# A change to a kernel

A Trainium2 kernel in raw Bass. Each change is traced through the code before it is run; then its result is given, and at the end why.

## The inputs

From the reference program:

~~~python
D_MODEL = 1024
BATCH = 1
SEQ = 1024
DEPTH = 1
N_META = 16
EPS = 1e-6
MLA_HEADS = 8
Q_LORA_RANK = 384
KV_LORA_RANK = 256
QK_NOPE_DIM = 128
QK_ROPE_DIM = 64
V_HEAD_DIM = 128
MLA_WIDTH = MLA_HEADS * V_HEAD_DIM
ROPE_THETA = 10000.0
Q_BLOCK = 128
HGRN_KEY_DIM = 128
HGRN_HEADS = D_MODEL // HGRN_KEY_DIM
HGRN_VAL_DIM = D_MODEL // HGRN_HEADS
HGRN_K_WIDTH = HGRN_HEADS * HGRN_KEY_DIM
HGRN_V_WIDTH = HGRN_HEADS * HGRN_VAL_DIM
CHUNK = 64
SUB_CHUNK = 16
N_SUB = CHUNK // SUB_CHUNK
HGRN_PAD = CHUNK - N_META
D_FF = -(-8 * D_MODEL // (3 * 256)) * 256
IN_SIZES = [Q_LORA_RANK, KV_LORA_RANK, QK_ROPE_DIM,
            HGRN_K_WIDTH, HGRN_K_WIDTH, HGRN_K_WIDTH, HGRN_V_WIDTH, HGRN_V_WIDTH,
            D_MODEL, D_MODEL]
IN_WIDTH = int(sum(IN_SIZES))
IN_SPLIT = [int(v) for v in np.cumsum(IN_SIZES)[:-1]]
kernel_name = "hybrid_mla_hgrn2_gated_encoder"
_drawn_inputs = setup_inputs
def setup_inputs(seed: int = 0) -> dict:
    key = jax.random.key(seed)
    ks = jax.random.split(key, 20)
    f32 = jnp.float32
    nrm = lambda k, shape, fan_in: jax.random.normal(k, shape, f32) * fan_in ** -0.5
    gain = lambda k, shape: 1.0 + 0.02 * jax.random.normal(k, shape, f32)
    return {
        "x": jax.random.normal(ks[0], (BATCH, SEQ, D_MODEL), f32),
        "meta_tokens": jax.random.normal(ks[1], (N_META, D_MODEL), f32),
        "g_mix_pre": gain(ks[2], (DEPTH, D_MODEL)),
        "w_in": nrm(ks[3], (DEPTH, D_MODEL, IN_WIDTH), D_MODEL),
        "g_cq": gain(ks[4], (DEPTH, Q_LORA_RANK)),
        "g_ckv": gain(ks[5], (DEPTH, KV_LORA_RANK)),
        "w_uq": nrm(ks[6], (DEPTH, Q_LORA_RANK, MLA_HEADS * (QK_NOPE_DIM + QK_ROPE_DIM)), Q_LORA_RANK),
        "w_ukv": nrm(ks[7], (DEPTH, KV_LORA_RANK, MLA_HEADS * (QK_NOPE_DIM + V_HEAD_DIM)), KV_LORA_RANK),
        "lb_logits": 0.1 * jax.random.normal(ks[8], (DEPTH + 1, 2, HGRN_K_WIDTH), f32),
        "g_hgrn": gain(ks[9], (DEPTH, HGRN_VAL_DIM)),
        "w_o": nrm(ks[10], (DEPTH, D_MODEL, D_MODEL), D_MODEL),
        "g_mix_post": gain(ks[11], (DEPTH, D_MODEL)),
        "g_ffn_pre": gain(ks[12], (DEPTH, D_MODEL)),
        "w_gate": nrm(ks[13], (DEPTH, D_MODEL, D_FF), D_MODEL),
        "w_up": nrm(ks[14], (DEPTH, D_MODEL, D_FF), D_MODEL),
        "w_down": nrm(ks[15], (DEPTH, D_FF, D_MODEL), D_FF),
        "g_ffn_post": gain(ks[16], (DEPTH, D_MODEL)),
    }
def setup_inputs(seed=0):
    import zlib
    import numpy as np
    out = dict(_drawn_inputs(seed))
    spreads = {}
    factors = {'meta_tokens': 2.798,
     'g_cq': 8.0,
     'g_ckv': 8.0,
     'lb_logits': 22.475,
     'g_hgrn': 25.128,
     'g_mix_post': 3.428,
     'g_ffn_pre': 3.474,
     'g_ffn_post': 17.473}
    for name, (base, spread) in spreads.items():
        noise = np.random.default_rng([zlib.crc32(name.encode()), seed]).standard_normal(out[name].shape)
        drawn = base * np.exp(spread * noise) if base else spread * noise
        out[name] = __import__('jax').numpy.asarray(drawn.astype(out[name].dtype))
    for name, factor in factors.items():
        out[name] = (out[name] * factor).astype(out[name].dtype)
    return out
~~~

## The kernel

This version passes the check below. Parts that the changes do not touch are left out, as marked.

~~~python
from contextlib import ExitStack
import numpy as np
import concourse.bass as bass
from concourse import mybir
F32 = mybir.dt.float32
F32R = mybir.dt.float32r
U32 = mybir.dt.uint32
ACT = mybir.ActivationFunctionType
ALU = mybir.AluOpType
AX = mybir.AxisListType
P = 128
D = 1024
# ... lines 13 to 21 left out
Q_RANK, KV_RANK, ROPE = 384, 256, 64
# ... lines 23 to 26 left out
CH = 128
NCH = SEQ // CH
SUB = 32
QUARTER = D // 4
HALF = 512
GC = HALF // CH
# ... lines 33 to 44 left out
class Signal:
    def __init__(self, sem, per):
        self.sem, self.per = sem, per
    def wait(self, eng, at, k, lag=0):
        n = at.count(self.per, k, lag)
        if at.j is None and n <= 0:
            return
        assert at.j is not None or n > 0
# ... lines 53 to 57 left out
class Weights:
    def __init__(self, nc, t, sb):
        self.raw = sb("w_raw", [P, 2 * KT * P], F32)
        with ExitStack() as place:
            self.over_hi, self.over_lo = (place.enter_context(nc.sbuf_tensor(f"over_w_{n}", [P, 2 * KT * P], F32))
# ... lines 63 to 76 left out
def normalize_and_values(nc, t, hn_hi, hn_lo, weights):
    with ExitStack() as c:
        def sb(name, shape, dt=F32):
            return c.enter_context(nc.sbuf_tensor(name, shape, dt))
# ... lines 81 to 94 left out
        bank = [c.enter_context(nc.psum_tensor(f"n_bank{i}", [P, HALF], F32)) for i in range(BANKS)]
# ... lines 96 to 109 left out
        PIECE = [slice(i * KT // 2, (i + 1) * KT // 2) for i in range(2)]
        def pieces(part):
            return 2 if part == 0 else part + 2
        def tokens(tile):
            return slice(tile * P, min((tile + 1) * P, L))
        def place(n):
            if n < BANKS:
                return bank[n][:, 0:QUARTER]
            if n < UNITS:
                return bank[n - 2][:, QUARTER:2 * QUARTER]
            return bank[(n - UNITS) % BANKS][:, 0:QUARTER]
        with nc.Block() as block:
# ... lines 122 to 153 left out
            def _(act):
# ... lines 155 to 176 left out
                def evict(n):
# ... lines 178 to 182 left out
                    if part < 2:
                        act.activation(stage[n % 2][0:rows, :], place(n)[0:rows, :], ACT.Copy,
                                       scale=token_rs[0:rows, 2 * tile:2 * tile + 1]).then_inc(v_copied, 1)
                    else:
                        act.copy(stage[n % 2][0:rows, :], place(n)[0:rows, :]).then_inc(v_copied, 1)
# ... lines 188 to 241 left out
            def _(dve):
# ... lines 243 to 272 left out
                for tile in range(UNITS):
                    at = tokens(tile)
                    dve.wait_ge(v_done, UNITS + tile + 1)
                    dve.tensor_tensor(X[:, :, at], X[:, :, at],
                                      rs[:, at].unsqueeze(1).to_broadcast([P, KT, at.stop - at.start]), ALU.mult
                                      ).then_inc(scaled, 1)
                    dve.wait_ge(hn_hi_done, tile + 1)
                    dve.tensor_tensor(hn_lo[:, :, at], X[:, :, at], hn_hi[:, :, at].bitcast(F32), ALU.subtract
# ... lines 281 to 305 left out
            def _(pe):
                def step(n, k):
# ... lines 308 to 310 left out
                    return three(pe, place(n), left["hi"], left["lo"], vw_hi[part % 2][:, k, :],
# ... lines 312 to 362 left out
        self.after = [sum(len(x) for x in chunks[:s + 1]) for s in range(6)]
# ... lines 364 to 382 left out
DVE_STEPS = [("weight", 1), ("queries", 0), ("keys", 0), ("gates", 0), ("sums", 0), ("ends_subtract", 0),
             ("sums", 1), ("ends_multiply", 0), ("ends_subtract", 1), ("keys", 1), ("weight", 2),
# ... lines 385 to 393 left out
def hgrn_heads(nc, t, hn_hi, hn_lo, weights):
    with ExitStack() as c:
        def sb(name, shape, dt=F32):
            return c.enter_context(nc.sbuf_tensor(name, shape, dt))
# ... lines 398 to 407 left out
        scores, diagonal = sb("scores", [P, GC, P]), sb("diagonal", [P, GC, P])
# ... lines 409 to 415 left out
        bank = [c.enter_context(nc.psum_tensor(f"h_bank{i}", [P, HALF], F32)) for i in range(8)]
        ends_bank, in_bank, o_bank, u_bank = bank[4:8]
# ... lines 418 to 432 left out
        zeroed, masks_filled, masks_made = t.sem("zeroed"), t.sem("masks_filled"), t.sem("masks_made")
# ... lines 434 to 446 left out
        def place(dd, name, g=0):
            a = {"q64": 0, "k64": 256, "q128": 512, "k128": 768, "q32": 1024, "k32": 1536, "q0": 2048 + g * HALF}[name]
            n = 256 if name in ("q64", "k64", "q128", "k128") else HALF
            return factor[dd][:, a:a + n]
        def in_time(dd, ap):
            return ap if dd == FWD else ap[:, ::-1]
        with nc.Block() as block:
# ... lines 454 to 488 left out
            def _(pool):
                pool.memset(scan_mask[:], 1).then_inc(masks_filled, 1)
                pool.wait_ge(masks_filled, 1)
                pool.memset(scan_mask[:, ::CH], 0).then_inc(masks_made, 1)
                pool.memset(diagonal[:], 0.0).then_inc(zeroed, 1)
                pool.memset(state[BWD][:, NCH - 1, :], 0.0).then_inc(zeroed, 1)
            @block.scalar
            def _(act):
# ... lines 497 to 510 left out
                def ends_act(h, dd):
                    ends_dif.wait(act, h, dd + 1)
                    edge = cum[dd][:, CH - 1:SEQ:CH] if dd == FWD else cum[dd][:, 0:SEQ:CH]
                    act.activation(decay[dd][:], edge, ACT.Exp).then_inc(ends_exp.sem, 1)
                    act.activation(ends[dd], ends[dd], ACT.Exp).then_inc(ends_exp.sem, 1)
                def ends_copy(h, i):
# ... lines 517 to 521 left out
                    act.copy(ends_t[dd][:, g * GC:(g + 1) * GC, :],
                             ends_bank[:].rearrange("p (u d) -> p u d", u=GC)).then_inc(ends_copied.sem, 1)
                def factors_act(h, i):
# ... lines 525 to 528 left out
                    act.activation(place(dd, "q32"), sub[dd][:, lo:lo + HALF], ACT.Exp)
                    act.activation(place(dd, "k32"), sub[dd][:, lo:lo + HALF], ACT.Exp, scale=-1.0)
                    act.activation(place(dd, "q0", g), cum[dd][:, lo:lo + HALF], ACT.Exp).then_inc(fac_exp.sem, 1)
# ... lines 532 to 582 left out
            def _(dve):
                def keys(h, dd):
# ... lines 585 to 588 left out
                def queries(h, _):
# ... lines 590 to 603 left out
                def ends_subtract(h, dd):
# ... lines 605 to 608 left out
                    edge = b[:, :, CH - 1:CH] if dd == FWD else b[:, :, 0:1]
# ... lines 610 to 612 left out
                    dve.tensor_tensor(ends[dd][:, 0:SEQ].rearrange("p (c l) -> p c l", c=NCH),
                                      edge.to_broadcast([P, NCH, CH]), b, ALU.subtract).then_inc(ends_dif.sem, 1)
# ... lines 615 to 618 left out
                def factors_subtract(h, i):
# ... lines 620 to 626 left out
                    for span, names in ((64, ("q64", "k64")), (128, ("q128", "k128"))):
                        n = HALF // span
                        refs = middle(dd, lo, span).to_broadcast([P, n, span // 2])
                        dve.tensor_tensor(place(dd, names[0]).rearrange("p (n l) -> p n l", n=n),
                                          spans(cum[dd], lo, n, span, dd == FWD), refs, ALU.subtract)
                        dve.tensor_tensor(place(dd, names[1]).rearrange("p (n l) -> p n l", n=n), refs,
                                          spans(cum[dd], lo, n, span, dd == BWD), ALU.subtract)
                    n = HALF // SUB
                    dve.tensor_tensor(sub[dd][:, lo:lo + HALF].rearrange("p (n l) -> p n l", n=n),
                                      cum[dd][:, lo:lo + HALF].rearrange("p (n l) -> p n l", n=n),
                                      middle(dd, lo, SUB).to_broadcast([P, n, SUB]), ALU.subtract
                                      ).then_inc(fac_dif.sem, 1)
                def middle(dd, lo, span):
                    b = cum[dd][:, lo:lo + HALF].rearrange("p (n l) -> p n l", n=HALF // span)
                    ref = span // 2 - 1 if dd == FWD else span // 2
                    return b[:, :, ref:ref + 1]
                def factors_multiply(h, i):
                    dd, g = GROUPS[i]
                    lo = g * HALF
                    fac_exp.wait(dve, h, i + 1)
                    q_done.wait(dve, h, 1)
                    for span in (64, 128):
                        n = HALF // span
                        for name, src, second in ((f"q{span}", q, dd == FWD), (f"k{span}", key[dd], dd == BWD)):
                            dst = place(dd, name).rearrange("p (n l) -> p n l", n=n)
                            dve.tensor_tensor(dst, dst, spans(src, lo, n, span, second), ALU.mult)
                    for name, src in (("q0", q), ("q32", q), ("k32", key[dd])):
                        at = place(dd, name, g)
                        last = dve.tensor_tensor(at, at, src[:, lo:lo + HALF], ALU.mult)
                    last.then_inc(fac_done.sem, 1)
                def states(h, i):
                    u_done.wait(dve, h, i + 1)
                    o_done.wait(dve, h, 2, lag=1)
                    if i == 0:
                        dve.tensor_copy(state[FWD][:, 0, :], u_bank[:, 0:P]).then_inc(state_done.sem, 1)
                        return
                    dd, g = TURNS[i - 1]
                    us = range(GC) if dd == FWD else range(GC - 1, -1, -1)
                    event = STATE_AFTER[i - 1]
                    for u in us:
                        ch = g * GC + u
                        to = ch + 1 if dd == FWD else ch - 1
                        if not 0 <= to < NCH:
                            continue
                        if not (dd == BWD and ch == NCH - 1):
                            state_done.wait(dve, h, event)
                        dve.scalar_tensor_tensor(out=state[dd][:, to, :], in0=state[dd][:, ch, :],
                                                 scalar=decay[dd][:, ch:ch + 1], in1=u_bank[:, u * P:(u + 1) * P],
                                                 op0=ALU.mult, op1=ALU.add).then_inc(state_done.sem, 1)
                        event += 1
                    assert event == STATE_AFTER[i]
                def keep(h, i):
                    dd, g = GROUPS[i]
                    if g == 0:
                        o_done.wait(dve, h, 2, lag=1)
                    else:
                        o_done.wait(dve, h, 1)
                    in_done.wait(dve, h, i + 1)
                    kept.wait(dve, h, *((i, 0) if i else (4, 1)))
                    if dd == BWD:
                        scores_done.wait(dve, h, *((1, 0) if g else (2, 1)))
                    dve.memset(waited[:], 0.0)
                    src = in_bank[:].rearrange("p (u t) -> p u t", u=GC)
                    last = keep_where("mask_f" if dd == FWD else "mask_b", scores, src)
                    if dd == BWD:
                        last = keep_where("ident", diagonal, src)
                    last.then_inc(kept.sem, 1)
                    if dd == BWD:
                        kept.wait(dve, h, i + 1)
                        dve.tensor_tensor(scores[:], scores[:], diagonal[:], ALU.add).then_inc(scores_done.sem, 1)
                def keep_where(mask, dst, src):
                    mask = t.const(mask).bitcast(U32)
                    return dve.copy_predicated(dst[:], mask.unsqueeze(1).to_broadcast([P, GC, P]), src)
                def output(h, g):
                    rs_done.wait(dve, h, 2 * g + 2)
                    if g:
                        r_out.wait(dve, h, 16)
                    else:
                        r_out.wait(dve, h, 32, lag=1)
                    dve.tensor_tensor(r[:], o_bank[:], rs[:], ALU.mult).then_inc(r_done.sem, 1)
                    r_done.wait(dve, h, 2 * g + 1)
                    dve.tensor_tensor(r[:], r[:], gate[:, g * HALF:(g + 1) * HALF], ALU.mult
                                      ).then_inc(r_done.sem, 1)
                dve.wait_ge(masks_made, 1)
                dve.wait_ge(zeroed, 2)
                def weight_lo(p, s):
                    w_hi_done.wait(dve, p, s + 1)
                    dve.tensor_tensor(w_lo[s % 2][:], w_raw[s % 2][:], w_hi[s % 2][:].bitcast(F32),
                                      ALU.subtract).then_inc(w_lo_done.sem, 1)
                steps = {"keys": keys, "queries": queries, "gates": gates, "sums": sums, "ends_subtract": ends_subtract, "ends_multiply": ends_multiply,
                         "factors_subtract": factors_subtract, "factors_multiply": factors_multiply,
                         "states": states, "keep": keep, "output": output}
                def both(p, h):
                    for name, i in DVE_STEPS:
                        if name == "weight":
                            if more(p, i):
                                weight_lo(p, i)
                        elif h is not None:
                            steps[name](h, i)
                iterations(dve, both)
            @block.tensor
            def _(pe):
                def turn(h, i):
                    if i == 0:
                        ends_done.wait(pe, h, 1)
                        ends_copied.wait(pe, h, 5, lag=1)
                        pe.matmul(ends_bank[0:META, 0:P], ends[FWD][:, SEQ:L], t.const("ident"), start=True,
                                  stop=True).then_inc(ends_turned.sem, 1)
                        return
                    dd, g = TURNS[i - 1]
                    ends_done.wait(pe, h, dd + 1)
                    ends_copied.wait(pe, h, i)
                    for u in range(GC):
                        a = (g * GC + u) * CH
                        last = pe.transpose(ends_bank[:, u * P:(u + 1) * P], ends[dd][:, a:a + CH],
                                            t.const("ident"))
                    last.then_inc(ends_turned.sem, 1)
                def updates(h, i):
                    ends_copied.wait(pe, h, i + 1)
                    if i == 0:
                        v_in.wait(pe, h, 32)
                        rs_done.wait(pe, h, 4, lag=1)
                        pe.matmul(u_bank[:, 0:P], ends_meta_t[:], values[0:META, TT, :], start=True,
                                  stop=True).then_inc(u_done.sem, 1)
                        return
                    dd, g = TURNS[i - 1]
                    state_done.wait(pe, h, STATE_AFTER[i - 1])
                    for u in range(GC):
                        ch = g * GC + u
                        last = pe.matmul(u_bank[:, u * P:(u + 1) * P], ends_t[dd][:, ch, :], values[:, ch, :],
                                         start=True, stop=True)
                    last.then_inc(u_done.sem, 1)
                def inside(h, i):
                    dd, g = GROUPS[i]
                    fac_done.wait(pe, h, i + 1)
                    if i:
# ... lines 763 to 772 stand in the diff
                            u, at = n * span // CH * CH, n * span % CH
# ... lines 774 to 782 stand in the diff
                    state_done.wait(pe, h, 15)
                    if g:
                        r_done.wait(pe, h, 1)
                    else:
                        r_done.wait(pe, h, 3, lag=1)
                    for u in range(GC):
                        ch, a = g * GC + u, slice(u * CH, (u + 1) * CH)
                        pe.matmul(o_bank[:, a], values[:, ch, :], scores[:, u, :], start=True, stop=False)
                        for dd in (FWD, BWD):
                            last = pe.matmul(o_bank[:, a], state[dd][:, ch, :], place(dd, "q0", g)[:, a],
                                             start=False, stop=(dd == BWD))
                    last.then_inc(o_done.sem, 1)
                def norm_sum(h, g):
                    o_squared.wait(pe, h, g + 1)
                    if g:
                        rs_done.wait(pe, h, 1)
                    pe.matmul(u_bank[:], t.const("ones"), square[:], start=True, stop=True
                              ).then_inc(o_summed.sem, 1)
                def project(p, h, s):
                    made = projections(p)
                    w_lo_done.wait(pe, p, s + 1)
                    for i, (a, w) in enumerate(made.chunks[s]):
                        e = made.first(s) + i
                        same = [x for x in range(e) if made.banks[x] == made.banks[e]]
                        if same:
                            proj_copied.wait(pe, p, same[-1] + 1)
                        else:
                            last_use = max(x for x in range(N_PROJ) if OF_HEAD.banks[x] == made.banks[e])
                            proj_copied.wait(pe, p, last_use + 1, lag=1)
                        out = bank[made.banks[e]][:, 0:w]
                        for k in range(KT):
                            last = three(pe, out, w_hi[s % 2][:, k, :], w_lo[s % 2][:, k, :], hn_hi[:, k, a:a + w],
                                         hn_lo[:, k, a:a + w], k == 0, k == KT - 1)
                            if k == KT - 1:
                                last.then_inc(proj_done.sem, 1)
                            if h is not None:
                                for at, name, j in PE_STEPS:
                                    if at == e * KT + k:
                                        steps[name](h, j)
                steps = {"turn": turn, "updates": updates, "inside": inside, "outputs": outputs,
                         "norm_sum": norm_sum}
                def both(p, h):
                    if h is not None and h.j is None and h.base == 0:
                        pe.wait_ge(zeroed, 2)
                    for s in range(6):
                        project(p, h, s)
                iterations(pe, both)
def dram_head(x, i):
    return x[bass.ds(i, 1)].rearrange("a p n -> (a p) n")
def dram_block(x, i):
    return x[bass.ds(i, 1)].rearrange("a p k m -> (a p) k m")
LK = (TT + 1) * P
TAIL = HALF // 2
HEAD = L - TAIL
KEYS = [(0, 384), (384, HEAD - 384), (HEAD, TAIL)]
def key_at(a, w):
    a += LP - L if a >= HEAD else 0
    return slice(a, a + w)
STAGES = 3
class Latents:
    def __init__(self, t, weights, memory, semaphores):
        def sb(name, shape, dt=F32):
            return memory.enter_context(t.nc.sbuf_tensor(name, shape, dt))
        def signal(name, per):
            return Signal(semaphores.enter_context(t.nc.semaphore(name)), per)
        self.mixed_first = sb("mixed_first", [P, KT, HALF])
        with ExitStack() as place:
            self.mixed_parts = {x: place.enter_context(t.nc.sbuf_tensor(f"mixed_first_{x}", [P, KT, HALF], F32R))
                                for x in ("hi", "lo")}
        self.parts = {(n, x): sb(f"{n}_{x}", [P, k, w], F32R)
                      for n, k, w in (("cq", QT, SEQ), ("ckv", KVT, LK)) for x in ("hi", "lo")}
        self.kr = sb("kr_pair", [P, LP], F32R)
        self.table = sb("rope_table", [P, LP])[:, 0:L]
        self.values_out = [semaphores.enter_context(t.nc.semaphore(f"mv_out{i}")) for i in range(STAGES)]
        self.weights = (*(x[0] for x in weights.blocks()),
                        signal("aw_in", 16), signal("aw_hi_done", 1), signal("aw_lo_done", 1))
def latents(nc, t, lat):
    with ExitStack() as c:
        def sb(name, shape, dt=F32):
            return c.enter_context(nc.sbuf_tensor(name, shape, dt))
        stage = [sb(f"mv_stage{i}", [P, HALF]) for i in range(STAGES)]
        w_raw = [sb(f"lw_raw{i}", [P, KVT, HALF]) for i in range(2)]
        w_hi = [sb(f"lw_hi{i}", [P, KVT, HALF], F32R) for i in range(2)]
        w_lo = [sb(f"lw_lo{i}", [P, KVT, HALF], F32R) for i in range(2)]
        aw_raw, aw_hi, aw_lo, aw_in, aw_hi_done, aw_lo_done = lat.weights
        TILES = [("ckv", 0), ("ckv", 1), ("cq", 0), ("cq", 1), ("cq", 2)]
        width = {"ckv": L, "cq": SEQ, "kr": L}
        chunks = {"ckv": CHUNKS3, "cq": CHUNKS2}
        raw = {x: t.raw[:, s * L:s * L + width[x[0]]] for s, x in enumerate(LATENTS)}
        square = {x: sb(f"l_square_{x[0]}{x[1]}", [P, width[x[0]]]) for x in TILES}
        rs = {n: sb(f"rs_{n}", [P, width[n]]) for n in ("ckv", "cq")}
        hi, lo = ({n: lat.parts[n, x] for n in ("ckv", "cq")} for x in ("hi", "lo"))
        turned = sb("kr_turned", [P, L])
        bank = [c.enter_context(nc.psum_tensor(f"l_bank{i}", [P, HALF], F32)) for i in range(8)]
        sum_banks = {"cq": bank[3:5], "ckv": bank[5:8]}
        sem = t.sem
        w_in, table_in = [sem(f"lw_in{i}") for i in range(2)], sem("table_in")
        w_hi_done, w_lo_done = sem("lw_hi_done"), sem("lw_lo_done")
        squared = {x: sem(f"squared_{x[0]}{x[1]}") for x in TILES}
        summed = {n: sem(f"summed_{n}") for n in rs}
        rs_done = {n: sem(f"rs_done_{n}") for n in rs}
        scaled, hi_done, lo_done = ([{n: sem(f"{e}_{n}") for n in width} for e in ("scaled", "hi_done", "lo_done")])
        turned_done, folded, padded = sem("kr_turned_done"), sem("kr_folded"), sem("latents_padded")
        v_done, v_copied = sem("mv_done"), sem("mv_copied")
        v_out = lat.values_out
        units = [(half, tile) for half in range(2) for tile in range(TT + 1)]
        BY_DVE = [("ckv", 1), ("cq", 2)]
        with nc.Block() as block:
            @block.sync
            def _(sp):
                sp.dma_start(w_raw[0][:], t.d["w_v"][0]).then_inc(w_in[0], 16)
                sp.dma_start(lat.table[:], t.d["rope"]).then_inc(table_in, 16)
                sp.dma_start(w_raw[1][:], t.d["w_v"][1]).then_inc(w_in[1], 16)
                sp.dma_start(aw_raw[:], t.d["w_head"][0]).then_inc(aw_in.sem, 16)
                for n, (half, tile) in enumerate(units):
                    rows = P if tile < TT else META
                    sp.wait_ge(v_copied, n + 1)
                    sp.dma_start(t.d_mv[0:rows, tile, half * HALF:(half + 1) * HALF],
                                 stage[n % STAGES][0:rows, :]).then_inc(v_out[n % STAGES], 16)
            @block.gpsimd
            def _(pool):
                for part in (hi["ckv"], lo["ckv"]):
                    pool.memset(part[:, :, L:].bitcast(F32), 0.0).then_inc(padded, 1)
                for b in range(2):
                    pool.wait_ge(w_hi_done, b + 1)
                    pool.tensor_tensor(w_lo[b][:], w_raw[b][:], w_hi[b][:].bitcast(F32),
                                       ALU.subtract).then_inc(w_lo_done, 1)
# ... lines 910 to 958 left out
            def _(dve):
# ... lines 960 to 973 left out
                for x, (a, w) in enumerate(KEYS):
                    dve.wait_ge(hi_done["kr"], x + 1)
                    low = slice(P - ROPE, P)
# ... lines 977 to 979 left out
            def _(pe):
# ... lines 981 to 994 left out
                for u, (half, tile) in enumerate(units):
                    if tile == 0:
                        pe.wait_ge(w_lo_done, half + 1)
                    if u >= 3:
                        pe.wait_ge(v_copied, u - 2)
                    cols = slice(tile * P, (tile + 1) * P)
                    for k in range(KVT):
                        last = three(pe, bank[5 + u % 3][:], hi["ckv"][:, k, cols], lo["ckv"][:, k, cols],
                                     w_hi[half][:, k, :], w_lo[half][:, k, :], k == 0, k == KVT - 1)
                    last.then_inc(v_done, 1)
def attention_heads(nc, t, weights, lat, used):
    with ExitStack() as c:
        def sb(name, shape, dt=F32):
            return c.enter_context(nc.sbuf_tensor(name, shape, dt))
# ... lines 1009 to 1035 left out
        bank = [c.enter_context(nc.psum_tensor(f"a_bank{i}", [P, HALF], F32)) for i in range(4)]
# ... lines 1037 to 1072 left out
        with nc.Block() as block:
            @block.sync
            def _(sp):
                for s in used:
                    sp.sem_clear(s)
                def both(p, h):
# ... lines 1079 to 1089 left out
                    if h is not None:
                        hh = h.index()
                        for i in range(2):
                            mix_done.wait(sp, h, i + 1, lag=1)
                            cols = slice(i * HALF, (i + 1) * HALF)
# ... lines 1095 to 1105 left out
            def _(pool):
# ... lines 1107 to 1110 left out
                for half in range(2):
                    pool.memset(q_rope["lo", half][ROPE:P, :].bitcast(F32), 0.0).then_inc(cleared, 1)
                pool.wait_ge(cleared, 4)
                def weights(at, k):
                    w_hi_done.wait(pool, at, k)
# ... lines 1116 to 1137 left out
            def _(act):
                def weights(at, k):
                    w_in.wait(act, at, 16 * k)
                    piece_done.wait(act, at, NP_ * (k - 1))
                    act.copy(w_hi[:], w_raw[:]).then_inc(w_hi_done.sem, 1)
                def piece(p, i):
# ... lines 1144 to 1150 left out
                    half = int(name[-1])
                    s_done.wait(act, p, (half + 1) * QS, lag=1)
                    piece_done.wait(act, p, i + 1)
                    act.copy(q_nope["hi", half][:], src).then_inc(piece_hi.sem, 1)
                def fold_high(p, half):
                    fold_done.wait(act, p, half + 1)
                    act.copy(q_rope["hi", half][:], o_bank[:]).then_inc(fold_hi.sem, 1)
# ... lines 1158 to 1209 left out
                def begin(p):
# ... lines 1211 to 1213 left out
                    for half in range(2):
                        fold_high(p, half)
# ... lines 1216 to 1226 left out
            def _(dve):
                def piece(p, i):
# ... lines 1229 to 1237 left out
                    half = int(name[-1])
                    if name.startswith("nope"):
                        dve.tensor_tensor(q_nope["lo", half][:], src, q_nope["hi", half][:].bitcast(F32),
                                          ALU.subtract).then_inc(piece_read.sem, 1)
                    else:
                        piece_done.wait(dve, p, i + 1)
                        fold_done.wait(dve, p, half)
                        dve.tensor_tensor(q_turned[:], src, table[:, a:a + w],
                                          ALU.mult).then_inc(piece_read.sem, 1)
                def fold_low(p, half):
                    fold_hi.wait(dve, p, half + 1)
                    dve.tensor_tensor(q_rope["lo", half][0:ROPE, :], o_bank[0:ROPE, :],
                                      q_rope["hi", half][0:ROPE, :].bitcast(F32), ALU.subtract
# ... lines 1251 to 1257 left out
                def find_shift(nxt, j):
                    x, i = nxt
                    e = i * QS + j
                    col = slice(j, j + 1)
# ... lines 1262 to 1268 left out
                def normalize(nxt, j):
                    x, i = nxt
                    e = i * QS + j
                    col = slice(j, j + 1)
# ... lines 1273 to 1344 left out
            def _(pe):
# ... lines 1346 to 1365 left out
                def fold(p, half, cur):
                    piece_read.wait(pe, p, 5 + 2 * half)
                    fold_lo.wait(pe, p, half)
# ... lines 1369 to 1373 left out
                def nope_terms(nxt, j, out, a, w):
                    x, i = nxt
                    par = x.base % 2
                    qs = slice(j * P, (j + 1) * P)
                    for n, (q, k) in enumerate((("hi", "hi"), ("hi", "lo"), ("lo", "hi"))):
                        pe.matmul(out, q_nope[q, i][:, qs], k_nope[k, par][:, key_at(a, w)], start=(n == 0), stop=False)
                def rope_terms(nxt, j, out, a, w):
                    x, i = nxt
                    qs = slice(j * P, (j + 1) * P)
# ... lines 1383 to 1478 left out
def output_and_ffn(nc, t, weights, mixed_first, mixed_out, last_mixed, last_rec):
    with ExitStack() as c:
        def sb(name, shape, dt=F32):
            return c.enter_context(nc.sbuf_tensor(name, shape, dt))
        def shared(*tensors):
            with ExitStack() as place:
                return [place.enter_context(nc.sbuf_tensor(n, shape, dt)) for n, shape, dt in tensors]
        MP_ = KT // 2
# ... lines 1487 to 1511 left out
        bank = [c.enter_context(nc.psum_tensor(f"f_bank{i}", [P, HALF], F32)) for i in range(8)]
# ... lines 1513 to 1520 left out
        K1, K2 = slice(0, MP_), slice(MP_, KT)
# ... lines 1522 to 1530 left out
        def hidden(x, s, f):
# ... lines 1532 to 1537 left out
            place, first = [(in_first, 0), (t_parts, T2), (in_first, MP_), (t_parts, T1), (t_parts, T3),
                            (in_second, MP_), (t_parts, T4)][p // 4]
            if place is t_parts:
                return t_parts[x][:, first, p % 4, :]
            return place[x][:, first + p % 4, :]
# ... lines 1543 to 1583 left out
        zeroed, summed, rs_done = sem("sum_zeroed"), sem("f_summed"), sem("f_rs_done")
# ... lines 1585 to 1588 left out
        result_banks, in_bank = bank[2:6], sem("result_in_bank")
# ... lines 1590 to 1609 left out
        with nc.Block() as block:
            @block.sync
            def _(sp):
# ... lines 1613 to 1638 left out
                def store_pair(pair, i):
                    f, half = ((0, 0), (1, 1), (0, 1), (1, 0))[i]
                    sp.wait_ge(pair_prod, at_pair(pair, i) + 1)
                    sp.dma_start(t.d_hidden[half, :, DIRECT + 2 * pair + f, :], hid[i % 2]).then_inc(hid_out[i % 2], 16)
                def load_hidden(s, g):
# ... lines 1644 to 1655 left out
                    place = (four(0), over_hi, over_lo, four(1), four(0))[g] if s == 0 else four((1, 0, 2, 3, 1, 0)[g])
                    sp.dma_start(place[:, 0:len(fs), :], t.d_hidden[s, :, fs.start:fs.stop, :]
# ... lines 1658 to 1780 left out
            def _(act):
# ... lines 1782 to 1878 left out
                def copy_last(i):
                    act.wait_ge(in_bank, i + 1)
# ... lines 1881 to 2014 left out
            def _(dve):
# ... lines 2016 to 2075 left out
                def pair_silu_of(mat, i):
                    at = at_pair(mat // 2, i) + 1
                    dve.wait_ge(pair_sig, at)
                    dve.tensor_tensor(hid[i % 2], hid[i % 2], gate_block[i % 2], ALU.mult).then_inc(pair_silu, 1)
                    dve.wait_ge(pair_silu, at)
# ... lines 2081 to 2097 left out
                def clear_sum(s):
                    if s:
                        dve.wait_ge(summed, 1)
                    dve.memset(sq_sum[:], 0.0).then_inc(zeroed, 1)
                    dve.wait_ge(zeroed, s + 1)
# ... lines 2103 to 2283 left out
            def _(pe):
# ... lines 2285 to 2378 left out
                def result_to_bank(i):
                    pe.wait_ge(f_scaled, KT + BY_PE[i] + 1)
                    pe.matmul(result_banks[i][:], t.const("ident"), y[1][:, BY_PE[i], :], start=False, stop=True
                              ).then_inc(in_bank, 1)
# ... lines 2383 to 2434 left out
def bass_hybrid_encoder_layer(nc, d, out):
    with ExitStack() as ctx:
# ... lines 2437 to 2452 left out
        ctx.enter_context(nc.sbuf_tensor("to_row", [P, 40], F32))
        weights = Weights(nc, t, lambda name, shape, dt: ctx.enter_context(nc.sbuf_tensor(name, shape, dt)))
        with nc.sbuf_tensor("raw", [P, RAW], F32) as raw:
            t.raw = raw
            with nc.sbuf_tensor("hn_hi", [P, KT, LP], F32R) as hi, nc.sbuf_tensor("hn_lo", [P, KT, LP], F32R) as lo, \
                    nc.sbuf_tensor("values_h", [P, TT + 1, P], F32) as t.values_h:
# ... lines 2459 to 2472 left out
def lay_out(x, meta_tokens, g_mix_pre, w_in, g_cq, g_ckv, w_uq, w_ukv, lb_logits, g_hgrn, w_o, g_mix_post,
# ... lines 2474 to 2478 left out
    at = np.cumsum([0, Q_RANK, KV_RANK, ROPE] + [D] * 7)
    col = dict(zip(["cq", "ckv", "kr", "q", "ff", "fb", "hi", "hg", "ga", "gh"], at))
# ... lines 2481 to 2521 left out
~~~

## The check

Each version is built for the chip and then run in the instruction-level simulator with its race detector on. The run must end, and the outputs must be finite and agree with the reference within bounds. A version can fail by a data race, a semaphore race, a deadlock, NaN or inf, wrong values, a read of memory that it has not written, or a refusal by the build. The simulator fills memory that was never written with NaN and refuses most reads of bytes that still belong to an earlier tile.

## Change 1, to the kernel above

~~~diff
--- before.py
+++ after.py
@@ -763,10 +763,6 @@
                         kept.wait(pe, h, i)
                     else:
                         kept.wait(pe, h, 4, lag=1)
-                    for u in range(GC):
-                        a = slice(u * CH, (u + 1) * CH)
-                        pe.matmul(in_bank[:, a], place(dd, "k32")[:, a], place(dd, "q32")[:, a], start=True,
-                                  stop=True)
                     for span in (128, 64):
                         half = span // 2
                         for n in range(HALF // span):
@@ -774,9 +770,13 @@
                             keys = at + (0 if dd == FWD else half)
                             queries = u + at + (half if dd == FWD else 0)
                             b = slice(n * half, (n + 1) * half)
-                            last = pe.matmul(in_bank[keys:keys + half, queries:queries + half],
-                                             place(dd, f"k{span}")[:, b], place(dd, f"q{span}")[:, b],
-                                             start=True, stop=True)
+                            pe.matmul(in_bank[keys:keys + half, queries:queries + half],
+                                      place(dd, f"k{span}")[:, b], place(dd, f"q{span}")[:, b],
+                                      start=True, stop=True)
+                    for n in range(HALF // SUB):
+                        at, b = n * SUB % CH, slice(n * SUB, (n + 1) * SUB)
+                        last = pe.matmul(in_bank[at:at + SUB, b], place(dd, "k32")[:, b], place(dd, "q32")[:, b],
+                                         start=True, stop=True)
                     last.then_inc(in_done.sem, 1)
                 def outputs(h, g):
                     scores_done.wait(pe, h, g + 1)
~~~

### Trace

**Step 1. The diff, hunk by hunk (all inside `inside(h, i)` on TensorE).**
- Hunk 1, removal: the loop over `u` of four matmuls `in_bank[:, a]`, each 128 partitions × 128 columns, from `place(dd, "k32")` and `place(dd, "q32")`, is gone. It held no wait and no increment.
- Hunk 2, first part: the span-128 and span-64 matmuls into `in_bank[keys:keys + half, queries:queries + half]` stay; only `last =` is dropped.
- Hunk 2, addition: `HALF // SUB` = 16 matmuls `in_bank[at:at + SUB, b]`, 32 × 32 each, with `start=True, stop=True`; `last.then_inc(in_done.sem, 1)` now sits on the sixteenth.

**Step 2. What the old code wrote.** `in_bank` is `[P, HALF]` = 128 × 512 fp32, one bank. The removed loop ran u = 0..3 over columns 0:128, 128:256, 256:384, 384:512, all 128 partitions. Every byte of the bank was written in every `inside` call, and the span matmuls then overwrote part of it.

**Step 3. What the new code writes, forward direction.** Coordinates are (partitions, columns), with 32-blocks (r, c) inside one chunk of 128 columns.
- Span 128, half 64, n = 0: `u, at` = 0, 0; keys 0, queries 64; written (0:64, 64:128). n = 3: (0:64, 448:512). Blocks r 0–1, c 2–3.
- Span 64, half 32, n = 0: (0:32, 32:64), block (0,1). n = 1: u = 0, at = 64; (64:96, 96:128), block (2,3). n = 7: u = 384, at = 64; (64:96, 480:512).
- New loop, n = 0: (0:32, 0:32). n = 3: at = 96, (96:128, 96:128). n = 5: at = 32, (32:64, 160:192). n = 15: (96:128, 480:512). Blocks (0,0) to (3,3).

The total per chunk is 4 + 2 + 4 = 10 of 16 blocks: the diagonal and everything above it. The six blocks with r > c are not written in a forward call.

**Step 4. Backward direction.** Span 128: keys 64, queries u, giving (64:128, u:u+64), blocks r 2–3, c 0–1. Span 64, n = 0: (32:64, 0:32), block (1,0); n = 1: (96:128, 64:96), block (3,2). With the diagonal this is the lower ten; the six blocks with r < c are untouched. No new block overlaps a span block, so the changed order of the writes alters no value.

**Step 5. Are the kept values the same?** The old element at partition p, column j of chunk u was the contraction of `k32` column u·128 + p with `q32` column u·128 + j. The new block n uses slice `b` = n·32:(n+1)·32 of both, lands at partitions n·32 mod 128 and columns `b`: the same products. All off-diagonal blocks of the needed triangle came from the span matmuls before as well. Each matmul has `start=True`; the Trainium skill, "PSUM — Partial Sum Buffer", states that such a matmul clears the written-bits of the bank and quadrants, not the data, and overwrites its own elements. Nothing accumulates in `in_bank`, so earlier blocks keep their numbers. The needed triangle is numerically unchanged.

**Step 6. Who reads `in_bank`, and over what range?** `keep` builds `src = in_bank[:].rearrange("p (u t) -> p u t", u=GC)` and issues `dve.copy_predicated(dst[:], mask.unsqueeze(1).to_broadcast([P, GC, P]), src)`. The source pattern is the whole bank, 128 × 512, whatever the mask selects. Question: is all of it written before the first `keep`?

**Step 7. The first trip.** `h_bank1`-style tensors are allocated in `hgrn_heads` as `nc.psum_tensor(f"h_bank{i}", ...)`, and `in_bank` is `bank[5]`, named `h_bank5`. Among the printed lines the only writer under the name `in_bank` is `inside`. `project` writes `bank[made.banks[e]]`; the list of banks is left out, but its reuse waits count only `proj_copied`, never `kept`, which fits banks 0–3 and not bank 5. `GROUPS` is left out too; both cases are traced.
- First group forward: head 0, i = 0, `in_done` reaches 1, `keep` reads (32:64, 0:32), (64:128, 0:64), (96:128, 64:96) and their copies in the other three chunks, none written.
- First group backward: the six upper blocks per chunk are read unwritten in the same way.

Either way 6 × 32 × 32 × 4 = 24,576 of 65,536 elements in the source have no writer under `h_bank5`. The earlier phase `normalize_and_values` used PSUM tensors `n_bank{i}`, so those bytes are either never written or still belong to that earlier tensor. The simulator refuses a read of the latter. The removed loop was the write that covered them, and nothing replaces it. This holds on every schedule.

**Step 8. Would NaN travel onward instead?** The masks' contents are left out. If `mask_f` selects the upper triangle, the predicated copy discards the unwritten blocks, and `ident` selects only the diagonal. `scores` then receives written values only, so the fault lies in the read itself rather than in the outputs. From the first call of the opposite direction on, the whole bank has been written once, and later reads find stale but owned data under the mask.

**Step 9. Semaphores.** `in_done` still gets one increment per call, matching `in_done.wait(dve, h, i + 1)`. The Trainium skill, "TensorE: Matmul & The Clock Gate", states that matmuls start and end in program order, so the increment on n = 15 covers all 28 matmuls. The waits `fac_done.wait(pe, h, i + 1)` and `kept.wait(pe, h, i)` or `kept.wait(pe, h, 4, lag=1)` precede the first matmul, which is now a span-128 one; VectorE's previous read of the bank is finished by then. Counts and order are intact, with no new cycle.

**Step 10. Legality and bank conflicts of the new matmuls.** Both operands span all 128 partitions from partition 0, so K = 128 and every matmul uses the same row tile. Outputs start at partitions 0, 32, 64, 96 with 32 columns of weights. The same TensorE page lists these four starts as column-tile positions and takes the column from the output's start partition; the PSUM page allows different column tiles in one bank. The span-64 matmuls use 32 and 96 in the backward direction with identical shapes. `place(dd, "k32")` has `HALF` columns and `b` ends at 512, in range. No memory is added.

**Step 11. Weighing.** Values, semaphores and operand rules hold. The certain finding is Step 7: the first `copy_predicated` names the full bank as source while six of sixteen blocks per chunk have no write under `h_bank5`. The residual doubt is whether the simulator counts masked-off source elements as read; if it did not, the version would pass. The forecast is a refused read of unwritten or foreign PSUM bytes at the first `keep` of head 0.

Verdict before the run: it reads memory that it has not written, or goes out of bounds (chance of passing: 14 in 100).

### Result

The version read memory that it had not written, or went out of bounds.

~~~text
RuntimeError: Attempt to read data for psum tensor h_bank5 (id: 14) accessed memory that's potentially conflicting with
  - n_bank5 (line 95, 
~~~

## Why change 1 failed

Another version passed the same check. Against the failing version:

~~~diff
--- before.py
+++ after.py
@@ -709,6 +709,7 @@
                                       ).then_inc(r_done.sem, 1)
                 dve.wait_ge(masks_made, 1)
                 dve.wait_ge(zeroed, 2)
+                dve.memset(in_bank[:], 0.0).then_inc(zeroed, 1)
                 def weight_lo(p, s):
                     w_hi_done.wait(dve, p, s + 1)
                     dve.tensor_tensor(w_lo[s % 2][:], w_raw[s % 2][:], w_hi[s % 2][:].bitcast(F32),
@@ -823,7 +824,7 @@
                          "norm_sum": norm_sum}
                 def both(p, h):
                     if h is not None and h.j is None and h.base == 0:
-                        pe.wait_ge(zeroed, 2)
+                        pe.wait_ge(zeroed, 3)
                     for s in range(6):
                         project(p, h, s)
                 iterations(pe, both)
~~~

`keep_where` issues `dve.copy_predicated(...)` with `src = in_bank[:].rearrange("p (u t) -> p u t", u=GC)`, the whole bank `h_bank5` (`in_bank` is `bank[5]`). In the passing kernel the removed loop over `u` wrote `in_bank[:, a]` on all 128 partitions for four 128-column chunks, so every byte was owned before that read. After the change one `inside` call writes 4 + 2 + 4 = 10 of the 16 32×32 blocks per chunk; 6 × 1024 × 4 = 24,576 elements still belong to `n_bank5` of `normalize_and_values`. The deciding rule is the simulator's, shown by the message: a predicated copy's read of bytes still held by an earlier tensor is refused, mask or not. The message names the tensors, not the instruction; the reader is likely the first `copy_predicated`.

The repair adds `dve.memset(in_bank[:], 0.0).then_inc(zeroed, 1)`, which writes the whole bank under its own name, and `pe.wait_ge(zeroed, 3)` holds the first head's matmuls behind it. The unowned read is removed. Whether the zeros are ever copied depends on `mask_f` and `mask_b`, which are not printed. If they select only the written triangle, the memset changes no output and likely only the checker objects; not run on a chip, and the printed lines do not settle it.

The trace in hindsight. Step 7 decided it: the first `keep` names the full bank as source while six of sixteen blocks per chunk have no writer under `h_bank5`. The result settles two open doubts: the simulator does refuse the read although a mask stands on it (Step 11), and the bytes belonged to an earlier tensor, `n_bank5`, rather than being never written (Step 7). Step 7 rested on left-out lines for `made.banks` and `GROUPS`, and inferred that `project` avoids bank 5; the message agrees. Step 8 rested on the unprinted masks and stays unsettled. No second fault was named.

To carry over. When a full-bank matmul write is narrowed to the blocks that are needed, map the written blocks against the whole source pattern of the first reader, a predicated copy included, and check that each byte has a writer under the current PSUM tensor's name.
